# A change to a kernel

A Trainium2 kernel in Tile. Each change is traced through the code before it is run; then its result is given, and at the end why.

## The inputs

From the reference program:

~~~python
D_MODEL = 1024
BATCH = 1
SEQ = 1024
DEPTH = 2
N_MIXERS = 3
BLOCK = 128
ROPE_THETA = 500000.0
ROPE_FRAC = 4
EPS = 1e-6
NEG_INF = -1e30
A_HEADS = 8
A_QK_DIM = 128
A_ROPE_DIM = A_QK_DIM // ROPE_FRAC
A_NOPE_DIM = A_QK_DIM - A_ROPE_DIM
A_V_DIM = 128
A_KV_RANK = 256
IDX_HEADS = 16
IDX_DIM = 64
TOPK_MAX = 256
B_HEADS = 16
B_KV_HEADS = 4
B_HEAD_DIM = 64
B_WINDOW = 128
C_HEADS = 8
C_HEAD_DIM = 128
C_BRANCHES = ((128, 1), (512, 4), (2048, 16))
MEM_LEN = 256
MEM_HEADS = 4
MEM_HEAD_DIM = 64
MEM_WIDTH = MEM_HEADS * MEM_HEAD_DIM
D_FF = 2816
CONV_WIDTH = 3
MIX_WIDTH = 1024
OUT_IN = MIX_WIDTH + MEM_WIDTH
A_SPLITS = (A_HEADS * A_QK_DIM, A_KV_RANK, A_ROPE_DIM, IDX_HEADS * IDX_DIM, IDX_DIM, IDX_HEADS, MEM_WIDTH)
B_SPLITS = (B_HEADS * B_HEAD_DIM, B_KV_HEADS * B_HEAD_DIM, B_KV_HEADS * B_HEAD_DIM, MEM_WIDTH)
C_SPLITS = (C_HEADS * C_HEAD_DIM, C_HEADS * C_HEAD_DIM, C_HEADS * C_HEAD_DIM, MEM_WIDTH)
N_A = len(range(0, DEPTH, N_MIXERS))
def setup_inputs(seed: int = 0) -> dict:
    key = jax.random.key(seed)
    ks = iter(jax.random.split(key, 40))
    def w(shape, fan_in):
        return jax.random.normal(next(ks), shape, jnp.float32) * fan_in ** -0.5
    def gain(shape):
        return 1.0 + 0.02 * jax.random.normal(next(ks), shape, jnp.float32)
    x = jax.random.normal(next(ks), (BATCH, SEQ, D_MODEL), jnp.float32)
    mem = jax.random.normal(next(ks), (BATCH, MEM_LEN, D_MODEL), jnp.float32)
    offset = jax.random.randint(next(ks), (BATCH, 1), 0, 4096, dtype=jnp.int32)
    positions = offset + jnp.arange(SEQ, dtype=jnp.int32)[None, :]
    return {
        'x': x, 'mem': mem, 'positions': positions,
        'g_mix': gain((DEPTH, D_MODEL)), 'g_ffn': gain((DEPTH, D_MODEL)),
        'g_mem': gain((D_MODEL,)), 'g_final': gain((D_MODEL,)),
        'w_mem_kv': w((DEPTH, D_MODEL, 2 * MEM_WIDTH), D_MODEL),
        'a_w_in': w((N_A, D_MODEL, sum(A_SPLITS)), D_MODEL),
        'a_kv_norm': gain((N_A, A_KV_RANK)),
        'a_w_uk': w((N_A, A_KV_RANK, A_HEADS, A_NOPE_DIM), A_KV_RANK),
        'a_w_uv': w((N_A, A_KV_RANK, A_HEADS, A_V_DIM), A_KV_RANK),
        'a_w_out': w((N_A, OUT_IN, D_MODEL), OUT_IN),
        'b_w_in': w((N_B, D_MODEL, sum(B_SPLITS)), D_MODEL),
        'b_sinks': 0.5 * jax.random.normal(next(ks), (N_B, B_HEADS), jnp.float32),
        'b_w_out': w((N_B, OUT_IN, D_MODEL), OUT_IN),
        'c_w_in': w((N_C, D_MODEL, sum(C_SPLITS)), D_MODEL),
        'c_w_out': w((N_C, OUT_IN, D_MODEL), OUT_IN),
        'f_w_up': w((DEPTH, D_MODEL, 2 * D_FF), D_MODEL),
        'f_conv_w': w((DEPTH, CONV_WIDTH, D_FF), CONV_WIDTH),
        'f_conv_b': 0.02 * jax.random.normal(next(ks), (DEPTH, D_FF), jnp.float32),
        'f_w_down': w((DEPTH, D_FF, D_MODEL), D_FF),
    }
def setup_inputs(seed=0):
    import zlib
    import numpy as np
    out = dict(_drawn_inputs(seed))
    spreads = {}
    factors = {'g_mix': 3.67,
     'g_ffn': 2.711,
     'g_mem': 8.0,
     'g_final': 7.517,
     'a_kv_norm': 8.0,
     'b_sinks': 64.0,
     'f_conv_b': 3.889}
    for name, (base, spread) in spreads.items():
        noise = np.random.default_rng([zlib.crc32(name.encode()), seed]).standard_normal(out[name].shape)
        drawn = base * np.exp(spread * noise) if base else spread * noise
        out[name] = __import__('jax').numpy.asarray(drawn.astype(out[name].dtype))
    for name, factor in factors.items():
        out[name] = (out[name] * factor).astype(out[name].dtype)
    return out
~~~

## The kernel

This version passes the check below. Parts that the changes do not touch are left out, as marked.

~~~python
from collections import deque
import numpy as np
import concourse.bass as bass
from concourse import mybir
from concourse.masks import make_identity
F32 = mybir.dt.float32
R32 = mybir.dt.float32r
I32 = mybir.dt.int32
BF16 = mybir.dt.bfloat16
AF = mybir.ActivationFunctionType
OP = mybir.AluOpType
AX = mybir.AxisListType
D, T, HT, MEM = 1024, 1024, 512, 256
DFF = 2816
NF = DFF // 128
EPS = 1e-6
NEG = -1e30
TOPK = 256
NB = 8
A_SCALE = 128.0 ** -0.5
MAGIC = 12582912.0
TWO_PI = 6.283185307179586
# ... lines 23 to 26 left out
    def __getattr__(self, name):
        return self
    def __call__(self, *a, **k):
        return self
    def __getitem__(self, i):
        return self
    def __enter__(self):
        return self
    def __exit__(self, *a):
        return False
class Weights:
    LOAD, SPLIT = 5, 2
    def __init__(self, t, order):
        self.t, self.order, self.seen = t, order, []
        self.pos = self.loaded = self.ready = 0
        self.ahead = self.LOAD
        self.raw, self.hl = {}, {}
    def _load(self):
        i = self.loaded
        name, idx = self.order[i]
        src = self.t.a[name][idx]
        raw = self.t.t4(1024)
        w = src.shape[-1]
        self.t.nc.sync.dma_start(raw[:, :w], src)
        self.raw[i] = (raw, w)
        self.loaded += 1
    def _split(self):
        i = self.ready
        while self.loaded <= i:
            self._load()
        nc, t = self.t.nc, self.t
        raw, w = self.raw.pop(i)
        hi, lo = t.t4(1024, dt=R32), t.t4(1024, dt=R32)
        nc.scalar.copy(hi[:, :w], raw[:, :w])
        nc.gpsimd.tensor_tensor(lo[:, :w], raw[:, :w], hi[:, :w].bitcast(F32), op=OP.subtract)
        self.hl[i] = (hi, lo)
        self.ready += 1
    def load(self, upto):
        while self.order and self.loaded < upto:
            self._load()
    def pump(self):
        n = len(self.order)
        self.load(min(n, self.pos + self.ahead))
        while self.ready < min(n, self.pos + self.SPLIT):
            self._split()
    def get(self, name, idx):
        if self.order is None:
            self.seen.append((name, idx))
            return _Null(), _Null()
        i = self.pos
        assert self.order[i] == (name, idx), (self.order[i], name, idx)
        while self.ready <= i:
            self._split()
        self.pos += 1
        self.pump()
        return self.hl.pop(i)
class Unit:
    def __init__(self, first, second, *args):
        self.P = self.before = None
        self.begun = False
        self._first = lambda: first(*args, self)
        self.second = lambda: second(*args, self)
    def first(self):
        self.begun = True
        return self._first()
class Trunk:
    def __init__(self, nc, pools, a, order):
        self.nc, self.a = nc, a
        self.sb, self.cst, self.ps, self.dr = pools
        self.w = Weights(self, order)
        self.bg = []
        self.clock = 0.0
        self.pending = deque()
    def t4(self, *shape, dt=F32):
        return self.sb.tile([128, *shape], dt, name="t4", tag="t4", bufs=self.N_T4)
    N_T4 = 47
    def t2(self, *shape, dt=F32):
        return self.sb.tile([128, *shape], dt, name="t2", tag="t2", bufs=4)
    def st(self, n=8):
        return self.sb.tile([128, 8], F32, name="st", tag="st", bufs=24)[:, :n]
    def psS(self):
        return self.ps.tile([128, 1024], F32, name="pS", tag="S", bufs=2)
    def psB(self):
        return self.ps.tile([128, 512], F32, name="pB", tag="B", bufs=4)
    def dma(self, out, in_):
        self.nc.sync.dma_start(out, in_)
    def store(self, key, dst, src):
        self.pending.append((self.clock + self.DEFER, key, dst, src))
    DEFER = 4000
    def flush(self, key):
        n = max((i + 1 for i, p in enumerate(self.pending) if p[1] == key), default=0)
        for _ in range(n):
            _, _, dst, src = self.pending.popleft()
            self.dma(dst, src)
    def load(self, key, dst, src):
        self.flush(key)
        self.dma(dst, src)
    def tick(self, ns):
        self.clock += ns
        while self.pending and self.pending[0][0] <= self.clock:
            _, _, dst, src = self.pending.popleft()
            self.dma(dst, src)
        for b in list(self.bg):
            b[2] += ns * b[1]
            while b[2] > 0 and b in self.bg:
                self._advance(b)
    def _advance(self, b):
        try:
            b[2] -= next(b[0])
        except StopIteration:
            self.bg.remove(b)
    def add_bg(self, gen, rate=1.0):
        b = [gen, rate, 0.0]
        self.bg.append(b)
        return b
    def finish_bg(self, *bs):
        for b in bs or list(self.bg):
            while b in self.bg:
                self._advance(b)
    def every(self, steps):
        for s in steps:
            self.tick(s())
    def mm3(self, out, a, b, start, stop):
        mm = self.nc.tensor.matmul
        mm(out, a[0], b[0], start=start, stop=False)
        mm(out, a[0], b[1], start=False, stop=False)
        mm(out, a[1], b[0], start=False, stop=stop)
    def evac_hl(self, hi, lo, src, scale=1.0):
        nc = self.nc
        if scale == 1.0:
            nc.scalar.copy(hi, src)
            nc.vector.tensor_tensor(lo, src, hi.bitcast(F32), op=OP.subtract)
        else:
            nc.scalar.mul(hi, src, scale)
            nc.vector.scalar_tensor_tensor(lo, src, scale, hi.bitcast(F32), op0=OP.mult, op1=OP.subtract)
    def constants(self):
        nc, c = self.nc, self.cst
        self.ident = c.tile([128, 128], F32, name="ident")
        if self.w.order is not None:
            make_identity(nc, self.ident)
        self.ones = c.tile([128, 1], F32, name="ones")
        nc.vector.memset(self.ones, 1.0)
        self.kvg = c.tile([128, 2], F32, name="kvg")
        self.conv = c.tile([128, 2, NF, 4], F32, name="conv")
        self.sink = c.tile([128, 16], F32, name="sink")
        self.nsink = c.tile([128, 16], F32, name="nsink")
        self.prev_a = c.tile([128, 2, NF, 2], F32, name="prev_a")
        self.wtok = c.tile([128, NB, 16], F32, name="wtok")
        self.m01 = c.tile([128, 256], F32, name="m01")
# ... lines 176 to 178 left out
        self.band = c.tile([128, 256], F32, name="band")
# ... lines 180 to 184 left out
        self.tri3 = c.tile([128, 128], F32, name="tri3")
# ... lines 186 to 188 left out
    def load_constants(self):
        a = self.a
        self.dma(self.kvg, a["kvg"])
        self.dma(self.conv, a["conv"])
        self.dma(self.sink, a["sinks"].to_broadcast([128, 16]))
    def scratch(self):
        d = self.dr
        self.x_d = [d.tile([128, 8, HT], F32, name=f"x_d{h}") for h in range(2)]
        self.qi_d = d.tile([128, 16, T], F32, name="qi_d")
        self.q_d = d.tile([2, 128, 8, T], F32, name="q_d")
        self.ki_d = d.tile([2, 64, T], F32, name="ki_d")
        self.kr_d = d.tile([2, 32, T], F32, name="kr_d")
        self.qm_d = [d.tile([2, 128, 2, HT], F32, name=f"qm_d{i}") for i in range(4)]
        self.kT_d = [d.tile([128, 2, HT], F32, name=f"kT_d{h}") for h in range(8)]
        self.v_d = [d.tile([2, 128, 4, 256], F32, name=f"v_d{p}") for p in range(4)]
        self.tab_d = d.tile([32, 2, T], F32, name="tab_d")
        self.qB_d = d.tile([128, 16, T], F32, name="qB_d")
        self.kB_d = d.tile([2, 256, T], F32, name="kB_d")
    def rope_tables(self):
        nc, a = self.nc, self.a
        pi = self.sb.tile([128, 256], I32, name="pos", tag="t4", bufs=self.N_T4)
# ... lines 210 to 234 left out
    def load_table(self, kind, hf):
        tab = self.t4(2, HT)
        ts = slice(hf * HT, hf * HT + HT)
        for cs in range(2):
            def rows(lo, n, rep, at):
                src = self.tab_d[lo:lo + n, cs, ts]
                if rep > 1:
                    src = src.rearrange("n (o t) -> n o t", o=1).to_broadcast([n, rep, HT])
                self.dma(tab[at:at + n * rep, cs], src)
            if kind == "q32":
                rows(0, 16, 8, 0)
            elif kind == "q16":
                rows(16, 8, 16, 0)
            elif kind == "small":
                rows(0, 16, 1, 0)
                rows(16, 8, 1, 16)
# ... lines 251 to 253 left out
        return tab
    def norm_add(self, acc, xp, last=False, n=HT):
        sq = self.t4(1024)
        self.nc.scalar.activation(sq, xp, AF.Square)
        self.fold_in(acc, sq, last, n)
    def fold_in(self, acc, sq, last, n, eng=None):
        eng = eng or self.nc.vector
        def fold(t):
            w = t.shape[-1] if self.w.order is not None else n
            while w > n:
                w //= 2
                eng.tensor_tensor(t[:, :w], t[:, :w], t[:, w:2 * w], op=OP.add)
            return t[:, :n]
        if last:
            if acc:
                acc[0] = fold(acc[0])
            sq = fold(sq)
        if acc:
            eng.tensor_tensor(acc[0], acc[0], sq, op=OP.add)
        else:
            acc.append(sq)
    def norm_scale(self, acc, n, nfeat):
        nc = self.nc
# ... lines 277 to 280 left out
        s = self.sb.tile([128, 8], I32, name="sti", tag="sti", bufs=2)[:, :nb]
# ... lines 282 to 295 left out
    NEWTON = 3500
    def norm_apply(self, rb, x, gain, per, out, pace=2500):
        nc, done = self.nc, []
        for i in range(len(x) + 1):
            if i < len(x):
                h = self.t4(1024).rearrange("p (k n) -> p k n", k=per)
                for k in range(per):
                    nc.vector.scalar_tensor_tensor(h[:, k], x[i][:, k], gain[:, i * per + k:i * per + k + 1], rb,
                                                   op0=OP.mult, op1=OP.mult)
                done.append(h)
                yield pace
            if i:
# ... lines 308 to 312 left out
                eng.tensor_tensor(lo, h, hi.bitcast(F32), op=OP.subtract)
                out.append((hi, lo))
    def norm_tail(self, acc, x, gain, out, wait=6000):
        yield wait
        rb = yield from self.norm_scale(acc, HT, D)
        yield from self.norm_apply(rb, x, gain, 2, out)
    def norm(self, x, gain, out, wait=0):
        acc = []
        yield wait
        for i, xp in enumerate(x):
            self.norm_add(acc, xp.rearrange("p k n -> p (k n)"), i == 3)
            yield 1500
        yield from self.norm_tail(acc, x, gain, out)
    def gained(self, xp, gain, i, out):
        nc = self.nc
        hi, lo = self.t4(2, HT, dt=R32), self.t4(2, HT, dt=R32)
        for k in range(2):
            gk = gain[:, 2 * i + k:2 * i + k + 1]
            nc.scalar.mul(hi[:, k], xp[:, k], gk)
            nc.vector.scalar_tensor_tensor(lo[:, k], xp[:, k], gk, hi[:, k].bitcast(F32), op0=OP.mult, op1=OP.subtract)
        out.append((hi, lo))
    def scale_later(self, acc, box, n=HT, wait=5000):
        yield wait
        box.append((yield from self.norm_scale(acc, n, D)))
    def scale_of(self, sqs, box, wait=1000):
        yield wait
        acc = []
        for i, sq in enumerate(sqs):
            self.fold_in(acc, sq, i == len(sqs) - 1, HT)
            yield 1200
        yield from self.scale_later(acc, box, wait=1000)
    def proj(self, out, unit, h, n0=0, n=HT):
        for k in range(8):
            ks = slice(k * 128, k * 128 + 128)
            hp = h[k // 2]
            self.mm3(out, (unit[0][:, ks], unit[1][:, ks]),
                     (hp[0][:, k % 2, n0:n0 + n], hp[1][:, k % 2, n0:n0 + n]), k == 0, k == 7)
            if k % 2:
                self.tick(6 * 216 * n / HT)
    def pair(self, name, j0, h, n0=0):
        S = self.psS().rearrange("p (j t) -> p j t", j=2)
        for e in range(2):
            self.proj(S[:, e, n0:], self.w.get(name, j0 + e), h, n0, HT - n0)
        return S[:, :, n0:]
# ... lines 357 to 362 left out
        def rest():
            yield 3000
            nc.gpsimd.tensor_tensor(t1[:, 0], t1[:, 0], t2[:, 1], op=OP.subtract)
            nc.vector.tensor_tensor(t1[:, 1], t1[:, 1], t2[:, 0], op=OP.add)
            yield 2500
            self.store_hl(key, t1, dst, in_sbuf=True)
        return self.add_bg(rest())
    def store_hl(self, key, src, dst, scale=1.0, in_sbuf=False):
        hi, lo = self.t4(2, HT, dt=R32)[:, :, :src.shape[-1]], self.t4(2, HT, dt=R32)[:, :, :src.shape[-1]]
        if in_sbuf:
            self.nc.scalar.copy(hi, src)
            self.nc.gpsimd.tensor_tensor(lo, src, hi.bitcast(F32), op=OP.subtract)
        else:
            self.evac_hl(hi, lo, src, scale)
        for e in range(2):
            self.store(key, dst(0, e), hi[:, e].bitcast(F32))
            self.store(key, dst(1, e), lo[:, e].bitcast(F32))
    def rotated_rows(self, S, tab, rows, rb=None):
# ... lines 381 to 384 left out
            nc.scalar.copy(x2[0:32], S[32:64])
        else:
            nc.vector.tensor_tensor(sm, S, rb, op=OP.mult)
            nc.scalar.copy(x2[0:32], sm[32:64])
        yield 2500
        t1, t2 = self.t4(2, HT), self.t4(2, HT)
        R = slice(0, rows)
        nc.gpsimd.tensor_tensor(t2[R, 0], x2[R], tab[R, 1], op=OP.mult)
        nc.gpsimd.tensor_tensor(t2[R, 1], sm[R], tab[R, 1], op=OP.mult)
        nc.vector.tensor_tensor(t1[R, 0], sm[R], tab[R, 0], op=OP.mult)
        nc.vector.tensor_tensor(t1[R, 1], x2[R], tab[R, 0], op=OP.mult)
        yield 3000
        nc.vector.tensor_tensor(t1[R, 0], t1[R, 0], t2[R, 0], op=OP.subtract)
        nc.vector.tensor_tensor(t1[R, 1], t1[R, 1], t2[R, 1], op=OP.add)
        yield 1500
        rh, rl = self.t4(2, HT, dt=R32), self.t4(2, HT, dt=R32)
        zh, zl = self.t2(HT, dt=R32), self.t2(HT, dt=R32)
        nc.scalar.copy(rh[R], t1[R])
        nc.scalar.copy(zh[64:128], sm[64:128])
        yield 1500
        nc.vector.tensor_tensor(rl[R], t1[R], rh[R].bitcast(F32), op=OP.subtract)
        nc.vector.tensor_tensor(zl[64:128], sm[64:128], zh[64:128].bitcast(F32), op=OP.subtract)
        return sm, [(rh, zh), (rl, zl)]
    def store_qmem(self, S, slot, rb=None):
        nc = self.nc
        ev, od = self.t4(2, HT, dt=R32), self.t4(2, HT, dt=R32)
        if rb is not None:
            sc = self.t4(2, HT)
            for e in range(2):
                nc.vector.tensor_tensor(sc[:, e], S[:, e], rb, op=OP.mult)
            S = sc
        nc.scalar.mul(ev[0:64], S[0:64], 0.125)
        nc.scalar.mul(od[64:128], S[64:128], 0.125)
        nc.vector.scalar_tensor_tensor(ev[64:128], S[0:64], 0.125, ev[0:64].bitcast(F32),
                                       op0=OP.mult, op1=OP.subtract)
        nc.vector.scalar_tensor_tensor(od[0:64], S[64:128], 0.125, od[64:128].bitcast(F32),
                                       op0=OP.mult, op1=OP.subtract)
        self.qm[slot] = (ev, od)
        self.marks.add(("qm", slot))
        if slot == 1:
            for e in range(2):
                self.store(("qm", slot), self.qm_d[slot][e], (ev, od)[e].bitcast(F32))
            del self.qm[slot]
    def load_qmem(self, slot):
        self.qm[slot] = [self.t4(2, HT, dt=R32) for _ in range(2)]
        for e in range(2):
            self.load(("qm", slot), self.qm[slot][e].bitcast(F32), self.qm_d[slot][e])
    def mem_norm(self):
        mt = []
        for i in range(2):
            m = self.t4(4, MEM)
            self.dma(m, self.a["mem"][:, 4 * i:4 * i + 4])
            mt.append(m)
        yield 8000
        acc = []
        for i, m in enumerate(mt):
            self.norm_add(acc, m.rearrange("p k n -> p (k n)"), i == 1, MEM)
            yield 1500
        yield 3500
        rb = yield from self.norm_scale(acc, MEM, D)
        self.mn = []
        yield from self.norm_apply(rb, mt, self.gains[:, 2], 4, self.mn)
    def mem_kv(self, l):
        nc, mn = self.nc, self.mn
        def hl(k, cols=slice(None)):
            return mn[k // 4][0][:, k % 4, cols], mn[k // 4][1][:, k % 4, cols]
        khh, kll = self.t4(4, MEM, dt=R32), self.t4(4, MEM, dt=R32)
        for f in range(2):
            u = self.w.get("mem_kv", 4 * l + f)
            S = self.psB()
            for k in range(8):
                ks = slice(k * 128, k * 128 + 128)
                self.mm3(S[:, :MEM], (u[0][:, ks], u[1][:, ks]), hl(k), k == 0, k == 7)
            own = [slice(0, 64), slice(64, 128)]
            for e in range(2):
                for rows in own:
                    nc.scalar.copy(khh[rows, 2 * f + e], S[own[e], :MEM])
            for e in range(2):
                for rows in own:
                    nc.vector.tensor_tensor(kll[rows, 2 * f + e], S[own[e], :MEM],
                                            khh[own[e], 2 * f + e].bitcast(F32), op=OP.subtract)
            yield 2600
        us = [self.w.get("mem_kv", 4 * l + 2 + i) for i in range(2)]
        v = self.t4(2, 2, MEM, dt=R32)
        for b in range(2):
            S = self.psB()
            for k in range(8):
                cs = slice((k % 4) * 256, (k % 4) * 256 + 256)
                u = us[k // 4]
                self.mm3(S[:, :256], hl(k, slice(b * 128, b * 128 + 128)), (u[0][:, cs], u[1][:, cs]),
                         k == 0, k == 7)
            self.evac_hl(v[:, 0, b], v[:, 1, b], S[:, :256])
            yield 2600
        self.mkv = (khh, kll, v)
    def mem_units(self, slot):
        nc, box = self.nc, {}
        def first(qd, unit):
            if not box:
                if slot not in self.qm:
                    self.load_qmem(slot)
                box["kv"], box["q"] = self.mkv, self.qm.pop(slot)
            khh, kll, v = box["kv"]
            unit.P = []
            for blk in (2 * qd, 2 * qd + 1):
                nm, l, r = self.st(4), self.st(4), self.st(4)
                Pt = self.t4(4, MEM)
                for g in range(2):
                    S = self.psB().rearrange("p (h m) -> p h m", h=2)
                    for e in range(2):
                        q = box["q"][e][:, g, blk * 128:blk * 128 + 128]
                        nc.tensor.matmul(S[:, e], q, khh[:, 2 * g + e], start=True, stop=False)
                        nc.tensor.matmul(S[:, e], q, kll[:, 2 * g + e], start=False, stop=True)
                    nc.vector.tensor_reduce(nm[:, 2 * g:2 * g + 2], S, axis=AX.X, op=OP.max, negate=True)
                    yield 450
                    for e in range(2):
                        hd = 2 * g + e
                        nc.scalar.activation(Pt[:, hd], S[:, e], AF.Exp, bias=nm[:, hd:hd + 1],
                                             accum_out=l[:, hd:hd + 1])
                yield 450
                nc.vector.reciprocal(r, l)
                for hd in range(4):
                    nc.gpsimd.tensor_scalar(Pt[:, hd], Pt[:, hd], r[:, hd:hd + 1], 1.0, op0=OP.mult, op1=OP.mult)
                unit.P.append(Pt)
                yield 0
        def second(qd, unit):
            v, pts = box["kv"][2], []
            if "o" not in box:
                box["o"] = (self.t4(2, HT, dt=R32), self.t4(2, HT, dt=R32))
            oh, ol = box["o"]
            for hd in range(6):
                if hd < 4:
                    Tp = self.psB()
                    for m in range(2):
                        for b in range(2):
                            nc.tensor.transpose(Tp[:, m * 256 + b * 128:m * 256 + b * 128 + 128],
                                                unit.P[b][:, hd, m * 128:m * 128 + 128], self.ident)
                    pt = self.t4(2, 2, 256, dt=R32)
                    self.evac_hl(pt[:, 0], pt[:, 1], Tp.rearrange("p (m q) -> p m q", m=2))
                    pts.append(pt)
                if hd > 1:
                    h0 = hd - 2
                    Dp = self.psB()
                    cs = slice((h0 // 2) * 128, (h0 // 2) * 128 + 128)
                    for m in range(2):
                        self.mm3(Dp[:, :256], (v[:, 0, m, cs], v[:, 1, m, cs]),
                                 (pts[h0][:, 0, m], pts[h0][:, 1, m]), m == 0, m == 1)
                    rows = slice((h0 % 2) * 64, (h0 % 2) * 64 + 64)
                    os_ = (rows, h0 // 2, slice(qd * 256, qd * 256 + 256))
                    self.evac_hl(oh[os_], ol[os_], Dp[rows, :256])
                if hd:
                    yield 1100
        return [Unit(first, second, qd) for qd in range(2)], lambda: box["o"]
    def wout_steps(self, name, cs, get_os, x, final):
        nc, box = self.nc, []
        def step(d):
            n, os = 2 * len(cs), [get_o() for get_o in get_os]
            if d % (8 // n) == 0:
                box[:] = [self.w.get(name, 2 * cs[0] + d // (8 // n))]
            u = box[0]
            Dp = self.psB()
            for f in range(n):
                at = f * (1024 // n) + d % (8 // n) * 128
                ds, o = slice(at, at + 128), os[f // 2]
                self.mm3(Dp, (u[0][:, ds], u[1][:, ds]), (o[0][:, f % 2], o[1][:, f % 2]), f == 0, f == n - 1)
            xd = x[d // 2][:, d % 2]
            nc.vector.tensor_tensor(xd, xd, Dp, op=OP.add)
            if final:
                final(d)
            return 1300 * len(cs)
        return [lambda d=d: step(d) for d in range(8)]
    def ffn(self, l, halves, fold=1, last=None, then=None):
        nc = self.nc
        G = {}
        def conv(f, hf, a, rb):
            cw, prev = self.conv[:, l, f], self.prev_a[:, l, f]
            uv = self.t4(2, HT)
            u, v = uv[:, 0], uv[:, 1]
            nc.vector.tensor_tensor(v, a, rb[0], op=OP.mult)
            nc.scalar.activation(u, v, AF.Identity, bias=cw[:, 3:4], scale=cw[:, 2:3])
            nc.vector.scalar_tensor_tensor(u[:, 1:], v[:, :HT - 1], cw[:, 1:2], u[:, 1:], op0=OP.mult, op1=OP.add)
            nc.vector.scalar_tensor_tensor(u[:, 2:], v[:, :HT - 2], cw[:, 0:1], u[:, 2:], op0=OP.mult, op1=OP.add)
            if hf == 0:
                nc.scalar.copy(prev, v[:, HT - 2:])
            else:
                nc.vector.scalar_tensor_tensor(u[:, 0:1], prev[:, 1:2], cw[:, 1:2], u[:, 0:1], op0=OP.mult, op1=OP.add)
                nc.vector.scalar_tensor_tensor(u[:, 0:2], prev, cw[:, 0:1], u[:, 0:2], op0=OP.mult, op1=OP.add)
            nc.scalar.activation(v, u, AF.Silu)
            nc.gpsimd.tensor_tensor(v, v, rb[0], op=OP.mult)
            return u, v
        def gate(f, hf, uv, b):
            u, v = uv
            nc.vector.tensor_tensor(u, v, b, op=OP.mult)
            if f % 2 == 0:
                G[hf, f // 2] = (self.t4(2, HT, dt=R32), self.t4(2, HT, dt=R32))
            gh, gl = G[hf, f // 2]
            nc.scalar.copy(gh[:, f % 2], u)
            nc.gpsimd.tensor_tensor(gl[:, f % 2], u, gh[:, f % 2].bitcast(F32), op=OP.subtract)
        def up(f):
            wa = self.w.get(f"up{l}", f)
            if f == 0:
                wb = self.w.get(f"up{l}", NF + f)
                for hf, x, h, rb, _ in halves:
                    a, b = self.psB(), self.psB()
                    self.proj(a, wa, h)
                    self.proj(b, wb, h)
                    while not rb:
                        self.tick(100)
                    gate(f, hf, conv(f, hf, a, rb), b)
                return
            uvs = []
            for i, (hf, x, h, rb, _) in enumerate(halves):
                a = self.psB()
                self.proj(a, wa, h)
                if i == len(halves) - 1:
                    wb = self.w.get(f"up{l}", NF + f)
                uvs.append(conv(f, hf, a, rb))
            for (hf, x, h, _, _), uv in zip(halves, uvs):
                b = self.psB()
                self.proj(b, wb, h)
                gate(f, hf, uv, b)
        def down(cs):
            us = [self.w.get(f"down{l}", 2 * c + i) for c in cs for i in range(2)]
            end = cs[-1] == NF // 2 - 1
            for hf, x, h, _, hook in halves:
                g = [(gh[:, i], gl[:, i]) for gh, gl in [G.pop((hf, c)) for c in cs] for i in range(2)]
                n = HT // 2 if end and hf == last else HT
                for q in range(HT // n):
                    t = slice(q * n, q * n + n)
                    for dp in range(4):
                        S = self.psS().rearrange("p (k t) -> p k t", k=2)[:, :, t]
                        for e in range(2):
                            ds = slice((2 * dp + e) * 128, (2 * dp + e) * 128 + 128)
                            for i, (u, (gh, gl)) in enumerate(zip(us, g)):
                                self.mm3(S[:, e], (u[0][:, ds], u[1][:, ds]), (gh[:, t], gl[:, t]),
                                         i == 0, i == len(us) - 1)
                            self.tick(640 * len(us) * n / HT)
                        nc.vector.tensor_tensor(x[dp][:, :, t], x[dp][:, :, t], S, op=OP.add)
                        if end:
                            hook(2 * dp + 1, q)
        ready = []
        for f in range(NF):
            up(f)
            if f == NF - 1 and then:
                then()
            if f % 2 == 0 and len(ready) >= fold:
                down(ready[:fold])
                del ready[:fold]
            elif f % 2:
                ready.append(f // 2)
        while ready:
            down(ready[:fold])
            del ready[:fold]
    def a_small(self, hf, h):
        S = self.psS()
        self.proj(S[:, :HT], self.w.get("a_in", 0), h)
        return S[:, :HT]
    def a_small_done(self, hf, S, tab, rb=None):
        nc = self.nc
        ts = slice(hf * HT, hf * HT + HT)
        def rest():
            sm, parts = yield from self.rotated_rows(S, tab, 32, rb)
            for hl, (r, z) in enumerate(parts):
                r, z = r.bitcast(F32), z.bitcast(F32)
                self.store("ki", self.ki_d[hl, 0:8, ts], r[16:24, 0])
                self.store("ki", self.ki_d[hl, 8:16, ts], r[16:24, 1])
                self.store("ki", self.ki_d[hl, 16:64, ts], z[80:128])
                self.store("kr", self.kr_d[hl, 0:16, ts], r[0:16, 0])
                self.store("kr", self.kr_d[hl, 16:32, ts], r[0:16, 1])
            yield 1000
            Tp = self.psB()
            for b in range(4):
                nc.tensor.transpose(Tp[:, b * 128:b * 128 + 128], sm[:, b * 128:b * 128 + 128], self.ident)
            nc.scalar.mul(self.wtok[:, 4 * hf:4 * hf + 4], Tp.rearrange("p (b f) -> p b f", b=4)[:, :, 64:80],
                          1.0 / 32)
            yield 5000
            self.load_kidx(hf)
        b = self.add_bg(rest())
        self._advance(b)
        return b
    def a_qidx(self, hf, h, tab, then=lambda: None):
        n0 = 256 if hf == 0 else 0
        tq = slice(hf * HT + n0, hf * HT + HT)
        for j in (0, 2, 4, 6):
            def dst(hl, e, j=j + 0):
                at = hl * 64 + (j + e) * 8
                return self.qi_d[at:at + 8].rearrange("i h t -> (i h) t")[:, tq]
            S = self.pair("a_in", 1 + j, h, n0)
            if j == 0:
                then()
                self.rope_store("qi", S, tab, n0, 1.0, dst)
            else:
                self.store_hl("qi", S, dst)
    def a_latent(self, hf, h, rb=None, then=lambda: None):
        nc = self.nc
        S = self.pair("a_in", 9, h)
        then()
        cf = self.t4(2, HT)
        if rb is None:
            nc.scalar.copy(cf, S)
        else:
            for e in range(2):
                nc.vector.tensor_tensor(cf[:, e], S[:, e], rb[0], op=OP.mult)
        def latent_norm():
            yield 3500
            acc = []
            self.norm_add(acc, cf.rearrange("p k n -> p (k n)"), True)
            yield 4500
            r = yield from self.norm_scale(acc, HT, 256)
            out = []
            yield from self.norm_apply(r, [cf], self.kvg, 2, out)
            self.cn[hf] = out[0]
        return self.add_bg(latent_norm())
    def a_q(self, hf, h, tab):
        ts = slice(hf * HT, hf * HT + HT)
        for j in (6, 0, 2, 4):
            def dst(hl, e, j=j + 0):
                at = (j + e) * 16
                return self.q_d[hl, at:at + 16].rearrange("i h t -> (i h) t")[:, ts]
            S = self.pair("a_in", 11 + j, h)
            if j == 6:
                self.rope_store("q", S, tab, 0, 1.0, dst)
            else:
                self.store_hl("q", S, dst)
    def a_first(self, raw, rb):
        S = self.psS().rearrange("p (j t) -> p j t", j=2)
        us = [self.w.get("a_in", 19 + e) for e in range(2)]
        for i in range(4):
            for e in range(2):
                for k in (2 * i, 2 * i + 1):
                    ks = slice(k * 128, k * 128 + 128)
                    self.mm3(S[:, e], (us[e][0][:, ks], us[e][1][:, ks]),
                             (raw[i][0][:, k % 2], raw[i][1][:, k % 2]), k == 0, k == 7)
            self.tick(2600)
        return S
    def load_kidx(self, hf):
        if hf == 0:
            self.ki = [self.t4(T, dt=R32) for _ in range(2)]
        ts = slice(hf * HT, hf * HT + HT)
        for hl in range(2):
            for dup in range(2):
                self.load("ki", self.ki[hl][64 * dup:64 * dup + 64, ts].bitcast(F32), self.ki_d[hl, :, ts])
    def load_qidx(self, blk, g):
        q = self.t4(8, 128, dt=R32)
        self.load("qi", q.bitcast(F32), self.qi_d[:, 8 * g:8 * g + 8, blk * 128:blk * 128 + 128])
        return q
    def indexer(self, blks):
        nc = self.nc
        todo = [(b, g) for b in blks for g in range(2)]
        q = self.load_qidx(*todo[0])
        yield 3000
        for k, (blk, g) in enumerate(todo):
            nxt = self.load_qidx(*todo[k + 1]) if k + 1 < len(todo) else None
            n = (blk + 1) * 128
            pieces = [(0, min(n, 512))] + ([(512, n)] if n > 512 else [])
            if g == 0:
                self.work[blk] = self.t4(1024)
            work = self.work[blk]
            for e in range(8):
                hd = 8 * g + e
                Sp = [self.psB() for _ in pieces]
                for i in range(2):
                    for p, (s0, s1) in zip(Sp, pieces):
                        nc.tensor.matmul(p[:, :s1 - s0], q[:, e], self.ki[i][:, s0:s1], start=i == 0, stop=i == 1)
                tmp = self.t4(1024)
                for p, (s0, s1) in zip(Sp, pieces):
                    nc.scalar.activation(tmp[:, s0:s1], p[:, :s1 - s0], AF.Relu)
                wv = self.wtok[:, blk, hd:hd + 1]
                if hd == 0:
                    nc.vector.tensor_scalar(work[:, :n], tmp[:, :n], wv, 1.0, op0=OP.mult, op1=OP.mult)
                else:
                    nc.vector.scalar_tensor_tensor(work[:, :n], tmp[:, :n], wv, work[:, :n], op0=OP.mult, op1=OP.add)
                yield 1.05 * n + 100
            if g:
                dg = work[:, blk * 128:n]
                nc.vector.tensor_tensor(dg, dg, self.tri3, op=OP.add)
            q = nxt
    def topk(self, blks, pace):
        nc, nb = self.nc, len(blks)
        wks = [self.work[b][:, :(b + 1) * 128] for b in blks]
        ints = self.sb.tile([128, 4, 4], I32, name="ti", tag="ti", bufs=2)
        found, flip, cand, keep = [ints[:, i, :nb] for i in range(4)]
        cnt = self.sb.tile([128, 4], F32, name="tc", tag="tc", bufs=2)[:, :nb]
        def count(op):
            last = None
            for i in range(nb + 1):
                if last:
                    nc.scalar.activation(last[0], last[0], AF.Copy, accum_out=last[1])
                if i < nb:
                    n = (blks[i] + 1) * 128
                    hit = self.sb.tile([128, 1024], BF16, name="hit", tag="hit", bufs=2)[:, :n]
                    nc.vector.tensor_scalar(hit, wks[i], cand[:, i:i + 1].bitcast(F32), 1.0, op0=op, op1=OP.mult)
                    last = hit, cnt[:, i:i + 1]
                yield pace
        nc.vector.memset(found, 0)
        nc.vector.memset(cand, 0)
        yield from count(OP.is_ge)
        nc.vector.tensor_scalar(flip, cnt, float(TOPK), -1.0, op0=OP.is_lt, op1=OP.mult)
        for bit in range(30, -1, -1):
            nc.vector.scalar_tensor_tensor(cand, found, 1 << bit, flip, op0=OP.bitwise_or, op1=OP.bitwise_xor)
            yield from count(OP.is_ge)
            nc.vector.tensor_scalar(keep, cnt, float(TOPK), float(1 << bit), op0=OP.is_ge, op1=OP.mult)
            nc.vector.tensor_tensor(found, found, keep, op=OP.bitwise_or)
        nc.vector.tensor_tensor(cand, found, flip, op=OP.bitwise_xor)
        yield from count(OP.is_gt)
        nc.vector.tensor_scalar(cnt, cnt, -1.0, float(TOPK), op0=OP.mult, op1=OP.add)
        for i, wk in enumerate(wks):
            n = (blks[i] + 1) * 128
            eq, rank = self.t4(1024)[:, :n], self.t4(1024)[:, :n]
            v = cand[:, i:i + 1].bitcast(F32)
            nc.vector.tensor_scalar(eq, wk, v, 1.0, op0=OP.is_equal, op1=OP.mult)
            nc.vector.tensor_tensor_scan(rank, eq, eq, 0.0, op0=OP.add, op1=OP.max)
            yield 1.6 * n + 200
            nc.vector.scalar_tensor_tensor(rank, rank, cnt[:, i:i + 1], eq, op0=OP.is_le, op1=OP.mult)
            nc.vector.scalar_tensor_tensor(wk, wk, v, rank, op0=OP.is_le, op1=OP.subtract)
            nc.vector.tensor_scalar(wk, wk, NEG, 1.0, op0=OP.mult, op1=OP.mult)
            yield 2.6 * n + 400
    def pipeline(self, units, lag, arrivals, rate=None, todo=()):
        n = len(units) + lag
        queue, due = deque(), 0.0
        for i in range(n):
            queue.extend(arrivals.get(i, ()))
            if rate:
                due = min(due + rate[i], len(queue))
                quota = int(due)
                due -= quota
            else:
                upto = min([k for k in arrivals if k > i] + [n])
                quota = -(-len(queue) // (upto - i))
            gens = []
            if i >= lag:
                gens.append(units[i - lag].second())
            if i < len(units) and not units[i].begun:
                if units[i].before:
                    units[i].before()
                gens.append(units[i].first())
            while gens:
                for g in list(gens):
# ... lines 822 to 835 left out
    def attn_a(self, hf):
# ... lines 837 to 840 left out
        def kv_steps(p):
            box = []
            def load(e):
# ... lines 844 to 850 left out
                if e == 0:
                    V[p] = [(self.t4(4, 256, dt=R32), self.t4(4, 256, dt=R32)) for _ in range(hf + 1)]
                elif hf:
                    for i in range(2):
                        self.load("v", V[p][0][i].bitcast(F32), self.v_d[p][i])
                return 0
            def kstep(e):
                if not box:
                    box.append(self.w.get("ukv", p))
                u, hd = box[0], 2 * p + e
                kt = kT[hd][hf]
# ... lines 862 to 869 left out
            def vstep(b2):
# ... lines 871 to 879 left out
                self.evac_hl(vv[0][:, 2 * b2:2 * b2 + 2], vv[1][:, 2 * b2:2 * b2 + 2], Dp)
                if not hf and b2 == 1:
                    for i in range(2):
                        self.store("v", self.v_d[p][i], vv[i].bitcast(F32))
# ... lines 884 to 886 left out
        def first(p, hd, qd, unit):
            unit.P, sts = [], []
            for bb in range(2):
                blk = 4 * hf + 2 * qd + bb
                n = (blk + 1) * 128
                S = self.psS()
# ... lines 893 to 900 left out
                nc.vector.tensor_tensor_reduce(Pt[:, :n], S[:, :n], mask, -A_SCALE, 3e38, op0=OP.add, op1=OP.min,
                                               accum_out=st[:, 0:1])
                unit.P.append(Pt)
                sts.append((st, n))
                yield 1.25 * n
            for Pt, (st, n) in zip(unit.P, sts):
# ... lines 907 to 911 left out
        def second(p, hd, qd, unit):
# ... lines 913 to 918 left out
            for c in range(nch + 2):
                if c < nch:
# ... lines 921 to 923 left out
                    for j in (2 * c, 2 * c + 1):
                        for b in range(2):
                            if j == i1 and b == 0:
                                continue
                            nc.tensor.transpose(Tp[:, at:at + 128], unit.P[b][:, j * 128:j * 128 + 128], self.ident)
# ... lines 929 to 951 left out
    def begin_a(self, att):
        units, kv_steps, _ = att
        for s in kv_steps(0):
            yield s()
        for u in units[:2]:
            yield from u.first()
    def run_a(self, att, x, mem, final):
        units, kv_steps, oT = att
        lag = 2
        self.w.ahead = 3
        arrivals = {lag: self.wout_steps("a_out", [4], [mem], x, None)}
        for p in range(3):
            at = 4 * p
            arrivals[at] = kv_steps(p + 1)
            arrivals[at + 4 + lag] = self.wout_steps("a_out", [p], [lambda p=p: oT[p]], x, None)
        self.pipeline(units, lag, arrivals)
        self.w.ahead = self.w.LOAD
        return self.wout_steps("a_out", [3], [lambda: oT[3]], x, final)
    def win_b(self, hf, h):
# ... lines 971 to 977 left out
        S = self.pair("b_in", 0, h)
# ... lines 979 to 1019 left out
        def qd(hl, j):
            return self.qB_d[hl * 64 + j * 8:hl * 64 + j * 8 + 8].rearrange("i h t -> (i h) t")[:, ts]
        for j in range(0, 8, 2):
            S = self.pair("b_in", 4 + j, h)
            if j == 0:
                self.rope_store("qB", S, tab, 0, 0.125, lambda hl, e: qd(hl, e))
            else:
                self.store_hl("qB", S, lambda hl, e: qd(hl, j + e), 0.125)
            if j == 4 and hf:
                yield
        if hf == 0:
            self.store_qmem(self.pair("b_in", 12, h), 2)
        self.finish_bg(bk)
    def attn_b(self, hf, x, final, todo):
        nc = self.nc
        Q, oT = {}, {}
        def load_q(g):
            q = Q[g] = [self.t4(2, HT, dt=R32) for _ in range(2)]
            for e in range(2):
                self.load("qB", q[e].bitcast(F32), self.qB_d[:, 4 * g + 2 * e:4 * g + 2 * e + 2, hf * HT:hf * HT + HT])
        def first(g, i, unit):
            if i == 0 and g < 3:
                load_q(g + 1)
            blk = 4 * hf + i
            lo = 128 if blk == 0 else 0
            S = self.psS().rearrange("p (h m) -> p h m", h=4)
# ... lines 1046 to 1102 left out
    def load_x(self, src):
        x = []
        for i in range(4):
            t = self.t4(2, HT)
            self.dma(t, src[:, 2 * i:2 * i + 2])
            x.append(t)
        return x
    def store_x(self, x, dst):
        for i in range(4):
            self.dma(dst[:, 2 * i:2 * i + 2], x[i])
            yield 4000
    def squares(self, x):
        acc = []
        def hook(d, q=0):
            if d % 2:
                self.norm_add(acc, x[d // 2].rearrange("p k n -> p (k n)"), d == 7)
        return acc, hook
    def prepare(self, x, gain):
        sqs, h = [], []
        def hook(d, q=0):
            if d % 2:
                i = d // 2
                self.gained(x[i], gain, i, h)
                sq = self.t4(1024)
                self.nc.scalar.activation(sq, x[i].rearrange("p k n -> p (k n)"), AF.Square)
                sqs.append(sq)
        return sqs, h, hook
    def run(self):
# ... lines 1131 to 1135 left out
        for i in range(4):
            t = self.t4(2, HT)
            self.dma(t, a["x"][0][:, 2 * i:2 * i + 2])
            x0.append(t)
            self.w.load(min(i + 1, 2))
        self.constants()
# ... lines 1142 to 1144 left out
        for i in range(4):
            self.gained(x0[i], g[:, 0], i, raw)
            if i < 2 and self.w.order:
                self.w._split()
        for i in range(4):
# ... lines 1150 to 1155 left out
        def first_norms():
            yield from self.scale_later(acc, rb, wait=10500)
            for _ in rope:
                pass
            yield from self.norm_apply(rb[0], x0, g[:, 0], 2, h0, 1500)
            yield from mem
        bn = self.add_bg(first_norms())
        Sq = self.a_first(raw, rb)
        def first_qmem():
            while not rb:
                self.tick(100)
            self.store_qmem(Sq, 0, rb[0])
        bgs = [self.a_latent(0, raw, rb, first_qmem)]
        tabs = self.load_table("small", 0), self.load_table("q16", 0)
        Ss = self.a_small(0, raw)
        while len(h0) < 4:
            self.tick(100)
        x0 = acc = None
# ... lines 1174 to 1176 left out
        def memory():
            yield from self.mem_kv(0)
            del self.mn
# ... lines 1180 to 1183 left out
        def index():
            yield 12000
            yield from self.indexer((2, 3))
            bt.append(self.add_bg(self.topk((2, 3), 950)))
            while "qi1" not in self.marks:
                yield 500
            yield 9000
            be[1] = 0.65
            yield from self.indexer((4, 5, 6, 7))
            late.append(self.add_bg(self.topk((4, 5, 6, 7), 2300)))
        late = []
        bt = []
        be = self.add_bg(index(), 1.0)
        self.finish_bg(b1)
        del x1
        bgs.append(self.a_small_done(1, self.a_small(1, h1), tabs[0]))
        self.a_qidx(1, h1, tabs[1])
        del tabs
# ... lines 1202 to 1204 left out
        tab = self.load_table("q32", 0)
        bgs.append(self.a_latent(1, h1))
        self.a_q(0, h0, tab)
        tab = self.load_table("q32", 1)
# ... lines 1209 to 1220 left out
        for hf in range(2):
            x = self.load_x(a["x"][hf])
            sqs, h, hook = self.prepare(x, g[:, 3])
            last = self.run_a(att, x, mem_o, hook)
            late[1] = 0.0
            self.every(last)
            rb = []
            bn = self.add_bg(self.scale_of(sqs, rb))
            del sqs
            acc, hook = self.squares(x)
            if hf == 0:
                late[1] = 1.0
                mem = self.mem_units(1)
                def memory():
                    while late in self.bg:
                        yield 1000
                    self.load_qmem(1)
                    yield 9000
                    yield from self.whole(mem[0])
                def then():
                    nonlocal att
                    att = self.attn_a(1)
                    bt.append(self.add_bg(self.spread(self.begin_a(att), 2500)))
                bt = [self.add_bg(memory())]
            else:
                hB0, x0 = [], self.load_x(self.x_d[0])
                b0 = self.add_bg(self.norm(x0, g[:, 1], hB0, 20000))
                def mem_kv():
                    yield 180000
                    yield from self.mem_norm()
                    yield from self.mem_kv(1)
                    del self.mn
                bt = [self.add_bg(mem_kv())]
            self.ffn(0, [(hf, x, h, rb, hook)], then=then if hf == 0 else None)
            self.finish_bg(bn, late, *bt)
            if hf == 0:
# ... lines 1257 to 1287 left out
        def early_h0():
            for i in range(4):
                self.gained(x0[i], g[:, 4], i, h0)
                yield 2500
        u0[2].before = lambda: x1[0]
        u1[0].before = lambda: lq1(0)
        def early_squares():
            for i in range(4):
                yield 7000
                self.norm_add(acc0, x0[i].rearrange("p k n -> p (k n)"), i == 3)
# ... lines 1298 to 1312 left out
        sums, outs = [[], [], []], [[], [], []]
        def last(x, j, t, n, add, engs):
            def hook(d, q=0):
                xp = x[d // 2][:, :, t]
                sq = self.t4(2, n)
                nc.scalar.activation(sq, xp, AF.Square)
                self.fold_in(sums[j], sq.rearrange("p k n -> p (k n)"), d == 7, n, add if d < 7 else None)
                o = self.t4(2, n)
                for k in range(2):
                    nc.scalar.mul(o[:, k], xp[:, k], g[:, 5, d - 1 + k:d + k])
                outs[j].append(o)
                if d == 7:
                    self.add_bg(self.final_norm(j, outs[j], sums[j], t, n, engs))
            return hook
        last0 = last(x0, 0, slice(0, HT), HT, nc.gpsimd, [nc.gpsimd])
        lasts = [last(x1, 1 + q, slice(256 * q, 256 * q + 256), 256, None,
                      [nc.vector]) for q in range(2)]
        def last1(d, q):
            lasts[q](d)
        self.ffn(1, [(0, x0, h0, rb0, last0), (1, x1, h1, rb1, last1)], last=1)
        self.finish_bg(self.bg[-1])
        self.finish_bg()
    def dma_first(self):
        self.gains = self.cst.tile([128, 6, 8], F32, name="gains")
        self.dma(self.gains, self.a["gains"])
    def final_norm(self, j, outs, acc, t, n, engs):
        yield 3500 if n == HT else 1500
        rb = yield from self.norm_scale(acc, n, D)
        if self.w.order is not None:
            rb = rb.rearrange("p (o n) -> p o n", o=1).to_broadcast([128, 2, n])
        yield 0 if n == HT else 2500
        for i, o in enumerate(outs):
            engs[i % len(engs)].tensor_tensor(o, o, rb, op=OP.mult)
            self.dma(self.a["out"][min(j, 1)][:, 2 * i:2 * i + 2, t], o)
            yield 1000
    @staticmethod
    def chain(fns):
        for f in fns:
            yield from f()
    @staticmethod
    def spread(gen, least):
        for ns in gen:
            yield max(ns, least)
    def whole(self, units, least=2500):
        return self.spread(self.chain([u.first for u in units] + [u.second for u in units]), least)
class LazyX:
    def __init__(self, load):
        self.load, self.x = load, None
    def __getitem__(self, i):
        if self.x is None:
            self.x = self.load()
        return self.x[i]
    def __iter__(self):
        return iter([self[i] for i in range(4)])
def trunk(tc, a):
    rec = Trunk(_Null(), [_Null()] * 4, {k: _Null() for k in a}, None)
    rec.run()
    nc = tc.nc
    with tc.tile_pool(name="sb", bufs=1) as sb, tc.tile_pool(name="cst", bufs=1) as cst, \
            tc.tile_pool(name="ps", bufs=1, space=bass.MemoryType.PSUM) as ps, \
            tc.tile_pool(name="dr", bufs=1, space=bass.MemoryType.DRAM) as dr, tc.manual_schedule():
        Trunk(nc, [sb, cst, ps, dr], a, rec.w.seen).run()
def _units(w, cols):
    cols = np.asarray(cols)
    ext = np.concatenate([w, np.zeros((w.shape[0], 1), w.dtype)], axis=1)[:, cols]
    return ext.reshape(8, 128, -1, 128).transpose(2, 1, 0, 3).reshape(-1, 128, 1024)
def _blocks(w, ns):
    out, at = [], 0
    for n in ns:
        out.append(w[at:at + 128 * n].reshape(n, 128, n, 1024 // n).transpose(2, 1, 0, 3).reshape(n, 128, 1024))
        at += 128 * n
    return np.concatenate(out)
def _rows(w):
    return w.reshape(-1, 128, 1024)
def _wide(w):
    return w.reshape(2, 4, 128, 256).transpose(0, 2, 1, 3).reshape(2, 128, 1024)
def _feat(x):
    return x.T.reshape(8, 128, -1).transpose(1, 0, 2)
def _pack(i):
# ... lines 1392 to 1412 left out
    return {
# ... lines 1414 to 1418 left out
        "kvg": i["a_kv_norm"][0].reshape(2, 128).T,
        "conv": conv.reshape(2, 4, NF, 128).transpose(3, 0, 2, 1),
        "sinks": i["b_sinks"],
        "mem_kv": np.concatenate([p for l in range(2) for p in (_units(mk[l], range(256)), _wide(mk[l][:, 256:]))]),
# ... lines 1423 to 1433 left out
def kernel(**inputs):
# ... lines 1435 to 1440 left out
    for name, arr in _pack(host).items():
        arr = np.ascontiguousarray(arr)
        arrays[f"in_{name}"] = arr
        aps[name] = nc.dram_tensor(f"in_{name}", arr.shape, mybir.dt.from_np(arr.dtype), kind="ExternalInput").ap()
    aps["out"] = nc.dram_tensor("out_0", (2, 128, 8, HT), F32, kind="ExternalOutput").ap()
# ... lines 1446 to 1451 left out
~~~

## The check

Each version is built for the chip and then run in the instruction-level simulator with its race detector on. The run must end, and the outputs must be finite and agree with the reference within bounds. A version can fail by a data race, a semaphore race, a deadlock, NaN or inf, wrong values, a read of memory that it has not written, or a refusal by the build. The simulator fills memory that was never written with NaN and refuses most reads of bytes that still belong to an earlier tile. Tile gives a tile its slot at its first write; tiles of one tag take their slots in the order in which the code first writes them, while other ready work may be reordered; a deadlock over slots is found when the kernel is built.

## Change 1, to the kernel above

~~~diff
--- before.py
+++ after.py
@@ -626,11 +626,11 @@
             up(f)
             if f == NF - 1 and then:
                 then()
-            if f % 2 == 0 and len(ready) >= fold:
+            if f % 2:
+                ready.append(f // 2)
+            elif len(ready) > fold:
                 down(ready[:fold])
                 del ready[:fold]
-            elif f % 2:
-                ready.append(f // 2)
         while ready:
             down(ready[:fold])
             del ready[:fold]
~~~

### Trace

1. The single hunk is in `ffn`. The odd branch `ready.append(f // 2)` moves first. The even branch now tests `len(ready) > fold` instead of `>= fold`. It touches the order of `up{l}` and `down{l}` weights, the lifetime of the `G` pairs (tag `t4`, `N_T4 = 47`), and the place of `then()` relative to the remaining `down` calls. No shape, PSUM tag or operand changes.

2. Trips with `fold=1`, before: f=1 appends 0; f=2 runs `down([0])`; f=20 runs `down([9])`; f=21 appends 10; the tail runs `down([10])`. After: f=1 appends 0; f=2 sees 1 > 1, false; f=3 makes `[0, 1]`; f=4 runs `down([0])`; f=12 runs `down([4])`; f=20 runs `down([8])`; f=21 makes `[9, 10]`; the tail runs 9, then 10. All eleven chunks run once, in rising order, so x receives the same sums. `end` is still true only for chunk 10, so the hooks still fire on final values.

3. Does the weight order break `assert self.order[i] == (name, idx)`? `trunk` first runs `rec.run()` through the same `ffn`, and `rec.w.seen` becomes the order. `ready` is an ordinary list in both passes, so the recording follows the new order. Closed.

4. Could `G.pop((hf, c))` miss a key, or read an unfilled pair? At f=4 chunk 0 was filled at f=0 and f=1. In the tail chunk 10 was filled at f=20 and 21. Every pair is complete before its pop.

5. What does the extra lag cost in slots? `gate` makes two `t4` tiles per half on even f. Formerly, at `down([0])` after f=2, pairs 0 and 1 were live. Now, at `down([0])` after f=4, pairs 0, 1 and 2 are. For one half the count goes from 4 to 6; for `ffn(1, ...)` with two halves, from 8 to 12.

6. Other `t4` tiles in `ffn(1)`: `x0` and `x1` hold four tiles each, 8, because `down` adds into them to the end. `h0` and `h1` hold four hi/lo pairs each, 16, because `up` reads them to f=21. The lines making `h1` are left out, but `proj` indexes `h[k // 2]` for four pairs. Subtotal 24.

7. Weights: after a `get`, `pump` leaves the fetched unit (2), two split units (4) and, with `LOAD = 5`, three raw tiles. `down` takes two: `us = [self.w.get(...) ...]`. In the second get, first unit 2, second unit 2 and next unit 2 are live, raw rises from 3 to 4 by `_load`, then `_split` writes `hi` and `lo`. The gpsimd subtract that first writes `lo` still reads `raw`, so that raw tile is not free: 8 + 4 = 12.

8. Sum at that `lo`: formerly 24 + 8 + 12 = 44. Now 24 + 12 + 12 = 48, against 47. The `uv` tiles are already dead there. No G pair can be released earlier: chunk 0 is read by the matmuls of this very `down`, which need the new `us` and come after both gets; chunks 1 and 2 are read later still. Raw tiles wait for later splits, and x and h for later work. So `lo` waits for a slot whose last reader comes later in the code, on another engine.

9. Does something reduce this? `ahead` is restored to `LOAD` by `run_a`; a change inside the left-out part of `attn_b` or `run` cannot be seen. Where `norm_scale` puts `rb` is also left out; a `t4` slot would only raise the sum.

10. Earlier, `ffn(0)` has one half: x 4, h 8, G now 6, weights 12, so 30 instead of 28. Beside it for hf 0 live the `work` tiles of four blocks, the `cn` latents, `mkv` (3), and `mem_units` tiles (`Pt`, `o`, `pt`). Also `then()` now comes before two `down` calls, so `begin_a` gets about 2 × 10240 ns of ticks instead of one, and allocates more beside G. That total includes left-out lines and cannot be formed, but it may exceed 47 sooner.

11. PSUM and DRAM: `psB` and `psS` use the same tags and evacuations, and `store` keys are untouched. No new access pair appears without Tile's tracked dependency.

12. Weighing: arithmetic and order hold. The extra pair per half pushes the two-half FFN to 48 tiles over 47 slots, which may close a cycle over slots that the build should find. The forecast is deadlock, the remaining doubt being an unseen smaller `ahead`.

Verdict before the run: it deadlocks (chance of passing: 10 in 100).

### Result

The version deadlocked.

~~~text
DeadlockException: Deadlock detected!
Tile t4_11875 (needed by I-11877, InstTensorTensor from kernel.py::61) is waiting for a slot of tag 't4' (without tag= or offset=, a tile's tag is its name) of pool 'sb' (bufs=47); all of that tag's slots are held by t4_10069, t4_10070, t4_10093, t4_10094, t4_10123, t4_10124, t4_10147, t4_10148, t4_10155, t4_10157, t4_10159, t4_10161, t4_10540, t4_10541, t4_10569, t4_10570, t4_10588, t4_10589, t4_10592, t4_10593, t4_11291, t4_11292, t4_11509, t4_11510, t4_11761, t4_11762, t4_11765, t4_11766, t4_11769, t4_11770, t4_11771, t4_11773, t4_11774, t4_11822, t4_11824, t4_11825, t4_11862, t4_11863, t4_ [cut]
If the tiles on a line above must be live at the same time, raise bufs= for their tag or give some of them another tag.
  line 1446, in kernel: with _tile.TileContext(nc) as tc:
~~~

## Trying a fix

Line 61 is the subtract writing `lo` in `_split`. The list, cut after t4_11863, sorts names as text. Spacing points to `ffn(0)` with `hf` 1, not step 8's `ffn(1)`: `load_x` gives 10155 to 10161, `hB0` 10540 to 10593. With `x` and `h`, these make 24. Three `G` pairs (11291, 11509, 11862) make 30; `mn` (11761 to 11766) and `khh`, `kll` (11769, 11770) make 36. The second get of `down` needs 12: 48 over 47. The even branch's `> fold` adds the pair and delays memory work by one 10240 ns `down`, so its next gets fall inside a `down`. The repair tried here takes fewer raw tiles and the old placement; another slot likely overruns SBUF. Lookahead 3 also cures step 8's count.

~~~diff
--- before.py
+++ after.py
@@ -623,4 +623,5 @@
                             hook(2 * dp + 1, q)
         ready = []
+        self.w.ahead = 3
         for f in range(NF):
             up(f)
@@ -635,4 +636,5 @@
             down(ready[:fold])
             del ready[:fold]
+        self.w.ahead = self.w.LOAD
     def a_small(self, hf, h):
         S = self.psS()
@@ -1247,5 +1249,5 @@
                 b0 = self.add_bg(self.norm(x0, g[:, 1], hB0, 20000))
                 def mem_kv():
-                    yield 180000
+                    yield 169760
                     yield from self.mem_norm()
                     yield from self.mem_kv(1)
~~~

With `ahead` 3 a split meets two raw tiles instead of four, so the two-half `down` needs 46 slots. Starting `mem_kv` 10240 ns earlier returns its gets to the up projections: 24, four `G`, six memory, two for `wa` and 12 weight tiles make 46 when `us` is fetched, or 48 with `LOAD`. Order recording follows both edits. The remaining risk is the left-out `norm_scale` and the exact tick at which memory work falls, against one spare slot. Chance of passing: 80 in 100.

The patched version passed the check.

The patched version passed, though not run on a chip. It cures the fault: fewer raw tiles are live and the later `down` stays. It gives up raw lookahead throughout `ffn`. The change of `ahead` and the change of `mem_kv` were not run apart, so the need for the earlier `mem_kv` is unproven; its tick rests on the left-out `norm_scale`. The forecast's "12 weight tiles make 46" is wrong: 10 make 46, 12 make the 48 of `LOAD`. Lowering `ahead` only around `down`'s gets is another place.

## Why change 1 failed

Three rules decide: by the check's text, tiles of one tag are first written in code order and take their slots there; a held slot is freed only after its tile's last use; and under `manual_schedule` each engine issues its instructions in the order written. At the second get in `down`, the oldest `G` pair is read by matmuls written after that get, and the raw tile is read by the very subtract that waits. The memory work's v gets fall inside this `down`; their matmuls read this `lo` and stand on PE ahead of the `down`'s remaining matmuls, so neither can free a slot for `lo`. Before the change one pair fewer was live there.

On a chip. The build stops while the instructions are being ordered, so no program exists and nothing reaches a chip.

The trace in hindsight. Steps 7 and 8 decided it: the second get in `down`, its `lo`, and the extra `G` pair.

Step 12 picks the wrong call: "pushes the two-half FFN to 48 tiles over 47 slots". The ids fit the earlier one-half `ffn(0, ...)` of `hf == 1`. The 24 + 12 + 12 = 48 of `ffn(1, ...)` stands as arithmetic, its `h1` on left-out lines, but whether it fails was not run. In the patched version, with `ahead` at 3, the same sum is 46.

Step 10 raised `ffn(0)`, but looked only beside `hf` 0. It missed the 12 tiles of `x0` and `hB0` and the six of `mn`, `khh` and `kll` beside `hf` 1. Its "it may exceed 47 sooner" is likely settled: `ffn(0, ...)` does exceed 47, but for `hf == 1`. Step 9's doubt about `ahead` rested on left-out lines; the held tiles fit `LOAD = 5`.

To carry over. When a change delays the consumer of tiles in a shared tag, count the live tiles against `bufs` at each first write of that tag made while the delayed tiles are held. Include the consumer's own weight fetches and the tiles and fetches of background generators, in every call.
